# A change to a kernel

A Trainium2 kernel in raw Bass. Each change is traced through the code before it is run; then its result is given, and at the end why.

## The inputs

From the reference program:

~~~python
D_MODEL = 1024
BATCH = 1
SEQ = 1024
DEPTH = 2
GRID_W = 64
CTX_LEN = 256
ATT_HEADS = 8
ATT_KV_HEADS = 2
ATT_HEAD_DIM = 64
ATT_WIDTH = ATT_HEADS * ATT_HEAD_DIM
KV_WIDTH = ATT_KV_HEADS * ATT_HEAD_DIM
WINDOW = 128
BLOCK = 128
ROPE_BASE = 10000.0
M_HEADS = 4
M_HEAD_DIM = 128
M_WIDTH = M_HEADS * M_HEAD_DIM
CONV_K = 5
CHUNK = 128
N_DIR = 2
MIX_WIDTH = ATT_WIDTH + M_WIDTH
EPS = 1e-6
SPLIT_SIZES = (ATT_WIDTH, KV_WIDTH, KV_WIDTH, ATT_WIDTH, M_WIDTH, M_WIDTH, M_WIDTH, M_WIDTH, M_WIDTH, N_DIR * M_HEADS, N_DIR * M_HEADS)
IN_COLS = 2 * ATT_WIDTH + 2 * KV_WIDTH + 5 * M_WIDTH + 2 * N_DIR * M_HEADS
DEPTH_2 = 1
MIX_WIDTH_2 = D_MODEL
N_MIXERS = 4
GROUP_WIDTH = MIX_WIDTH_2 // N_MIXERS
ATT_HEADS_2 = 4
ATT_VDIM = GROUP_WIDTH // ATT_HEADS_2
ATT_QK = ATT_VDIM // 2
Q_BLOCK = 128
CONV_WIDTH = 31
CONV_GROUPS = 4
FNET_GROUPS = 4
SGU_CHUNK = 128
SGU_GROUPS = 4
D_FF = 4 * D_MODEL
A_COLS = 3 * GROUP_WIDTH
B_COLS = 2 * GROUP_WIDTH
C_COLS = GROUP_WIDTH
def setup_inputs(seed=0):
    out = dict(first_inputs(seed))
    for name, value in second_inputs(seed + 1).items():
        if name != "x":
            out[name + "_2"] = value
    return out
def setup_inputs(seed=0):
    import zlib
    import numpy as np
    out = dict(_drawn_inputs(seed))
    spreads = {}
    factors = {'norm_g': 4.315, 'conv_b': 24.695, 'sink': 8.0, 'head_g': 5.747}
    for name, (base, spread) in spreads.items():
        noise = np.random.default_rng([zlib.crc32(name.encode()), seed]).standard_normal(out[name].shape)
        drawn = base * np.exp(spread * noise) if base else spread * noise
        out[name] = __import__('jax').numpy.asarray(drawn.astype(out[name].dtype))
    for name, factor in factors.items():
        out[name] = (out[name] * factor).astype(out[name].dtype)
    return out
~~~

## The kernel

This version passes the check below. Parts that the changes do not touch are left out, as marked.

~~~python
from contextlib import ExitStack
import numpy as np
import concourse.bass as bass
from concourse import mybir
F32 = mybir.dt.float32
BF16 = mybir.dt.bfloat16
F16 = mybir.dt.float16
F32R = mybir.dt.float32r
ACT = mybir.ActivationFunctionType
ALU = mybir.AluOpType
AX_X = mybir.AxisListType.X
P = 128
D_MODEL = 1024
KT = D_MODEL // P
SEQ, CTX = 1024, 256
NX, NC = SEQ // P, CTX // P
NTOK = SEQ + CTX
NTILE = NX + NC
DEPTH = 2
HEADS, KV, DH = 8, 2, 64
# ... lines 21 to 25 left out
WIN = 3 * P
NKEY = WIN + CTX
# ... lines 28 to 40 left out
class Chain:
    def __init__(self, sem):
        self.sem, self.base, self.n = sem, 0, 0
    def start(self, base):
        self.base, self.n = base, 0
    def __call__(self, eng, ins):
        ins.then_inc(self.sem, 1)
        self.n += 1
        eng.wait_ge(self.sem, self.base + self.n)
def host_constants():
# ... lines 51 to 100 left out
    rows, four = np.arange(P)[:, None, None], np.arange(4)[None, :, None]
# ... lines 102 to 113 left out
def host_layout(inputs):
    f = np.float32
    def rows(w):
        return w.reshape(w.shape[0] // P, P, w.shape[1]).transpose(1, 0, 2)
# ... lines 118 to 120 left out
    def spread(v):
        return np.broadcast_to(v[None], (P,) + v.shape)
# ... lines 123 to 134 left out
    o["conv_w"] = cols(i["conv_w"]).transpose(0, 1, 3, 2)
    gate = np.zeros((36, DEPTH, 2), f)
    for d in range(2):
        for n in range(2):
# ... lines 139 to 157 stand in the diff
    blocks = (np.concatenate([hg[:, 0:P], ha[:, 0:P], hg[:, P:], ha[:, P:]], 1), np.concatenate([hc, hv], 1),
              np.concatenate([hu, hvv], 1), np.concatenate([hq, hk], 1))
    o["w_in2"] = np.stack([rows(b) for b in blocks])
    o["w_out2"] = np.stack([rows(b) for b in np.split(two["w_out"], 2, 1)])
    o["w_up"] = np.stack([rows(b) for b in np.split(two["w_up"], D_FF // FG, 1)])
    o["w_down"] = np.stack([rows(b) for b in np.split(two["w_down"], D_FF // FG, 0)])
    o["lam"] = spread(np.stack([two[n] for n in ("lam_q1", "lam_k1", "lam_q2", "lam_k2")]))
    o["subln_g"] = np.tile(two["subln_g"], 2)[:, None]
    o["norm1_g"], o["norm2_g"], o["final_g2"] = cols(two["norm1_g"]), cols(two["norm2_g"]), spread(i["final_g_2"])
# ... lines 167 to 179 left out
def build(nc, A, out):
    with ExitStack() as ctx:
        def sb(name, shape, dt=F32):
            return ctx.enter_context(nc.sbuf_tensor(f"{name}_sb", shape, dt))
        ident = sb("ident", [P, P])
# ... lines 185 to 188 left out
        ident_bf = sb("ident_bf", [P, P], BF16)
# ... lines 190 to 200 left out
        sink = sb("sink", [P, DEPTH, HEADS])
# ... lines 202 to 209 left out
        lsum = sb("lsum", [P, 2, HEADS])
# ... lines 211 to 213 left out
        recip = sb("recip", [P, 2, HEADS])
# ... lines 215 to 218 left out
        XH, XL, V_TM, TW, TS = 0, 10240, 20480, 22016, 38400
        QT, KR, CST, ROWS, TRIG, ROPE, ACC = 26112, 31232, 33920, 36504, 39064, 41112, 42904
# ... lines 221 to 226 left out
        def part(at, *shape):
            n = int(np.prod(shape))
            assert at + n <= ARENA, (at, shape)
            return shaped(arena[:, at:at + n], shape)
        def rounded(name, at, *shape):
            n = int(np.prod(shape))
            assert at + n <= ARENA, (at, shape)
            return shaped(nc.alloc_sbuf_tensor_at(f"{name}_sb", [P, n], F32R, offset=arena_at + 4 * at)[:, :], shape)
# ... lines 235 to 240 left out
        v_tm = part(V_TM, NTILE + 2, P)
# ... lines 242 to 257 left out
        q_t = part(QT, 4, NTILE, P)
        q_flat = part(QT, 4, NTOK)
        k_raw = part(KR, P + KV * NTOK)
# ... lines 261 to 265 left out
        acc = part(ACC, 1292)
        mqk_st = [part(ACC + 1292 + NTOK * u, NTOK) for u in range(2)]
        row_hl = [rounded(f"row_hl{n}", ROWS + NTOK * n, NTOK) for n in range(2)]
# ... lines 269 to 280 stand in the diff
        dec_y = [part(XL + 6152 + 512 * d, MH, P) for d in range(2)]
        p_t = [part(XL + 7176 + 512 * d, MH, P) for d in range(2)]
        q_w = [part(XL + 8200 + 512 * d, MH, P) for d in range(2)]
        k_w = [part(XL + 9224 + 512 * d, MH, P) for d in range(2)]
        qk_ring = [[part(TW + 2048 * d + 1024 * u, 2 * MH, P) for u in range(2)] for d in range(2)]
        mv_ring = [[part(CST + 384 + 1032 * d + 516 * u, MH, MD + 1) for u in range(2)] for d in range(2)]
        w_out = part(QT, KT, D_MODEL)
        mix_st = [part(XL + 5120 + 1024 * u, KT, P) for u in range(2)]
        x_new = [part(XL + 7168 + 1024 * u, D_MODEL) for u in range(2)]
# ... lines 290 to 297 left out
        gate, gate_c, final_g = part(ACC, D_MODEL), part(ACC + 1024, D_MODEL), part(ACC + 1024, D_MODEL)
        sq_junk = part(ROWS, D_MODEL)
        sq_last = part(ROWS + 1024, D_MODEL)
        ps = ctx.enter_context(nc.psum_tensor("ps", [P, 8, 512], F32))
# ... lines 302 to 386 left out
        def first_block_layer(l, block, sems):
            def sem(name):
                sems.append(nc.alloc_semaphore(name=f"{name}_{l}"))
                return sems[-1]
            def sem_per_layer(name):
                return {l: sem(name)}
# ... lines 393 to 405 left out
            ada_own = ada_sems("own", 4) if l == 0 else None
            ada_after = ada_sems("after", 2) if l < DEPTH - 1 else None
# ... lines 408 to 415 left out
            pads = sem_per_layer("pads")
# ... lines 417 to 420 left out
            ft_trig, ft_mm, ft_ev, ft_rot, ft_rope_a, ft_rope, ft_conv, ft_silu = [sem_per_layer(n) for n in (
                "ft_trig", "ft_mm", "ft_ev", "ft_rot", "ft_rope_a", "ft_rope", "ft_conv", "ft_silu")]
            ft_rotfree = sem_per_layer("ft_rotfree")
            ft_az_st = sem_per_slot("ft_az_st")
            ft_chain = {l: Chain(sem("ft_chain"))}
            g_abs, g_ln, g_rows, g_exp, g_tr, g_cols = [sem_per_layer(n) for n in (
                "g_abs", "g_ln", "g_rows", "g_exp", "g_tr", "g_cols")]
            g_chain = {l: Chain(sem("g_chain"))}
            g_act_chain = {l: Chain(sem("g_act_chain"))}
            a_mask = sem_per_layer("a_mask")
# ... lines 431 to 438 stand in the diff
                "m_s", "m_k", "m_m", "m_w", "m_y", "m_d", "m_kw", "m_qs", "m_p", "m_num", "m_del", "m_c", "m_h", "m_init")]
            m_chain = {l: Chain(sem("m_chain"))}
            m_inv = sem_per_layer("m_inv")
            m_sel_ld, m_zero, m_high, m_rows = sem("m_sel_ld"), sem("m_zero"), sem("m_high"), sem("m_rows")
            p_w, p_fg = sem_per_layer("p_w"), sem_per_layer("p_fg")
            p_x, p_o, p_z, p_store = [sem_per_slot(n) for n in ("p_x", "p_o", "p_z", "p_store")]
# ... lines 445 to 458 stand in the diff
            def tm_products():
                made = []
                for b in range(4):
                    for t in range(NTILE if b >= 2 else layer_tiles(l)):
                        made.append((b, t))
# ... lines 464 to 475 left out
            def _(sp):
# ... lines 477 to 479 left out
                def load_main(of, s, bufs, k):
# ... lines 481 to 483 left out
                    sp.dma_start(bufs[k % n], A["w_ada"][of, k][:, 0:2 * D_MODEL]).then_inc(s["ld"][k % n], 16)
                def load_gate(of, s, bufs, k):
                    sp.wait_ge(s["use"], KT + max(0, k - 1))
                    sp.dma_start(bufs[k % 2], A["w_ada"][of, k][:, 2 * D_MODEL:]).then_inc(s["ld"][k % 2], 16)
# ... lines 488 to 503 left out
                def norm_tm(l):
# ... lines 505 to 518 left out
                    for i, (b, t) in enumerate(made):
# ... lines 520 to 524 left out
                        if t == 0 and b == 3:
                            sp.wait_ge(tm_mm, i)
                            for n in (1, 2):
                                sp.dma_start(ft_raw[n % 2], A["w_ft"][l, n - 1]).then_inc(ft_w[l][n % 2], 16)
# ... lines 529 to 532 left out
                def ft(l):
# ... lines 534 to 536 left out
                    for n in range(3, F_TILES):
                        sp.wait_ge(ft_mm[l], n - 1)
                        sp.dma_start(ft_raw[n % 2], A["w_ft"][l, n - 1]).then_inc(ft_w[l][n % 2], 16)
                def attention(l):
                    sp.wait_ge(ft_silu[l], 8)
                    sp.dma_start(wmask, A["wmask"].bitcast(BF16)).then_inc(a_mask[l], 16)
                    for u in range(2):
                        sp.wait_ge(ft_az_st[l][u], 16 * 2)
                    def load_az(b, u):
                        sp.dma_start(az_st[u], az_dram[l][:, :, b, :].rearrange("j p n -> p j n")).then_inc(a_az[l][u], 16)
# ... lines 547 to 550 left out
                    with sp.Fori(0, NX // 2 - 1) as i:
                        for u in range(2):
                            sp.wait_ge(a_out[l], 2 * i + u + 1)
                            load_az(2 * i + u + 2, u)
                    if l < DEPTH - 1:
                        for t in range(NX, NTILE):
                            sp.wait_ge(a_out[l], t - 1)
                            load_az(t, t % 2)
                def mlstm(l):
# ... lines 560 to 564 left out
                    def step(j, tiles, outputs, next_tile, next_outputs):
# ... lines 566 to 571 left out
                        if j == 1:
                            sp.wait_ge(a_out[l], nt)
                            sp.dma_start(w_out, A["w_out"][l]).then_inc(p_w[l], 16)
                    mlstm_steps(step, nt > NX)
                def output(l):
                    nt = layer_tiles(l)
                    if l == DEPTH - 1:
                        sp.dma_start(final_g, A["final_g"]).then_inc(p_fg[l], 16)
# ... lines 580 to 630 left out
            def _(pe):
# ... lines 632 to 708 left out
                def ft(l):
# ... lines 710 to 749 left out
                    for n, row in enumerate((row_a, row_w, row_b)):
                        for t in range(NTILE):
                            mm = pe.transpose(ps[:, n, 36 * t:36 * t + 36], row[:, t * P:(t + 1) * P], ident[0:36, 0:36])
# ... lines 753 to 755 left out
                    mm.then_inc(g_tr[l], 1)
                def attention(l):
                    pe.wait_ge(g_cols[l], 4)
# ... lines 759 to 778 stand in the diff
                        n = 0
                        for bank, tiles, copied, done in zip((4, 5), turned(n_win), (a_t_dve, a_t_act), (a_t, a_t2)):
                            if not isinstance(s, int) or s > 0:
                                pe.wait_ge(copied[l], s)
                            for at in range(tiles):
# ... lines 784 to 806 stand in the diff
                        for h in range(HEADS):
                            turn(s0 + h, h, n_win)
                            if h + 2 < HEADS:
                                scores(s0 + h + 2, b, u, h + 2, n_win)
# ... lines 811 to 830 stand in the diff
                    pe.wait_ge(m_init[l], 1)
                    pe.wait_ge(m_high, 3)
                    pe.wait_ge(m_rows, 2)
# ... lines 834 to 961 left out
            def _(dve):
                def bcast(col, n):
                    return col.unsqueeze(2).to_broadcast([col.shape[0], col.shape[1], n])
                def setup():
# ... lines 966 to 969 left out
                    dve.tensor_copy(ident_bf[:, :], ident[:, :]).then_inc(setup_dve, 1)
                    dve.tensor_scalar(neg_sink[:, :, :], sink[:, :, :], -1.0, None, ALU.mult).then_inc(setup_dve, 1)
                def rows_of(s, of, rows, bias, bank):
                    dve.memset(rows, 0.0).then_inc(s["row"], 1)
# ... lines 974 to 976 left out
                    for j in range(4):
                        at = slice(32 * j, 32 * j + 2)
                        dve.tensor_tensor(rows[at, :], ps[at, bank, :], bias[at, 0, :], ALU.add).then_inc(s["row"], 1)
                def columns_of(s, of, bank):
# ... lines 981 to 986 left out
                    dve.scalar_tensor_tensor(out=mod_scale[:, :, :], in0=mod[:, :, KT:2 * KT], scalar=1.0,
                                             in1=norm_g[:, of, :].unsqueeze(1).to_broadcast([P, 2, KT]), op0=ALU.add, op1=ALU.mult).then_inc(s["mod"], 1)
# ... lines 989 to 994 left out
                def scale_rows(t):
                    c = t % 8
                    dve.wait_ge(nt_sq, t + 1)
                    dve.tensor_scalar(stat[:, 1, c:c + 1], stat[:, 0, c:c + 1], 1.0 / D_MODEL, EPS, ALU.mult, ALU.add).then_inc(nt_ms, 1)
                    dve.wait_ge(nt_rs, t + 1)
                    dve.tensor_scalar(xt[t % 3], xt[t % 3], stat[:, 2, c:c + 1], None, ALU.mult).then_inc(nt_xs, 1)
                def low_tm(b):
                    dve.wait_ge(tm_w_hi, b + 1)
                    dve.tensor_tensor(tm_lo[b], tm_raw[b], tm_hi[b].bitcast(F32), ALU.subtract).then_inc(tm_w_lo, 1)
# ... lines 1004 to 1011 left out
                def norm_tm(l):
# ... lines 1013 to 1025 left out
                    def low(p):
                        dve.wait_ge(nt_hi, p + 1)
                        dve.tensor_tensor(xn_lo[:, :, 2 * p:2 * p + 2, :].rearrange("p k t n -> p k (t n)"), xm[p % 2],
                                          xn_hi[:, :, 2 * p:2 * p + 2, :].rearrange("p k t n -> p k (t n)").bitcast(F32), ALU.subtract).then_inc(nt_lo, 1)
# ... lines 1030 to 1086 left out
                    dve.memset(v_tm[:, NX + 1, :], 0.0).then_inc(pads[l], 1)
# ... lines 1088 to 1103 left out
                def low_ft(n):
                    u = n % 2
                    dve.wait_ge(ft_w_hi, n)
                    dve.tensor_tensor(ft_lo[u], ft_raw[u], ft_hi[u].bitcast(F32), ALU.subtract).then_inc(ft_w_lo, 1)
# ... lines 1108 to 1212 left out
                def attention(l):
                    ch, fin = a_chain[l], a_fin[l]
                    def head_max(s, u, h, n_win):
                        dve.wait_ge(a_s[l], s + 1)
                        r = h % 2
                        at = ps_flat[:, 1024 * r + P:1024 * r + P + NKEY] if n_win else ps[:, 2 * r + 1, 0:CTX]
                        ch.start(s)
# ... lines 1220 to 1239 stand in the diff
                        later = not isinstance(b, int) or b > 0
# ... lines 1241 to 1248 stand in the diff
                                head_max(s0 + h + 2, 1 - u, h + 2 - HEADS, next_win)
                            if h == HEADS - 3:
# ... lines 1251 to 1261 stand in the diff
                        dve.wait_ge(m_high, n + 1)
                        dve.tensor_tensor(row_hl[n][64:100, :], (row_m, row_i)[n], row_hl[n][0:36, :].bitcast(F32), ALU.subtract).then_inc(m_rows, 1)
                    def rows(g):
                        return slice(g * DH, (g + 1) * DH)
                    def split_keys(g):
                        own, other, at = rows(g), rows(1 - g), slice(P + g * NTOK, P + (g + 1) * NTOK)
                        dve.tensor_copy(k_hi[other, at], k_raw[own, at])
                        dve.wait_ge(a_kh[l], g + 1)
                        dve.tensor_tensor(k_lo[other, at], k_raw[own, at], k_hi[own, at].bitcast(F32), ALU.subtract).then_inc(a_kl[l], 1)
# ... lines 1271 to 1299 stand in the diff
                    dve.memset(c_state, 0.0).then_inc(m_init[l], 1)
                    def before(n, d, tile):
                        c = n - 2 * (NTILE - nt)
# ... lines 1303 to 1323 left out
                    def denominators(n, d, tile):
# ... lines 1325 to 1332 left out
                        dve.reciprocal(den[:, d, 3, :], den[:, d, 2, :]).then_inc(m_inv[l], 1)
# ... lines 1334 to 1356 left out
                def output(l):
                    nt = layer_tiles(l)
                    def heads_norm(t, u):
# ... lines 1360 to 1367 left out
                        dve.tensor_tensor(h_n.rearrange("p (h v) -> p h v", h=MH), h_g[u].rearrange("p (h v) -> p h v", h=MH),
                                          bcast(stat[:, 2, 0:MH], MD), ALU.mult).then_inc(p_hn[l], 1)
                    def residual(t, u, gate):
# ... lines 1371 to 1379 left out
                        if l == DEPTH - 1:
                            dve.wait_ge(f_sq, t + 1)
                            dve.tensor_scalar(stat[:, 1, 4:5], stat[:, 0, 4:5], 1.0 / D_MODEL, EPS, ALU.mult, ALU.add).then_inc(f_ms, 1)
# ... lines 1383 to 1407 left out
            def _(act):
# ... lines 1409 to 1412 left out
                def high_tm(b):
                    act.wait_ge(tm_w[b], 16)
                    act.activation(tm_hi[b], tm_raw[b], ACT.Copy).then_inc(tm_w_hi, 1)
                def high_ft(n):
                    u = n % 2
                    act.wait_ge(ft_w[l][u], 16 * ((n + 1) // 2))
                    act.activation(ft_hi[u], ft_raw[u], ACT.Copy).then_inc(ft_w_hi, 1)
                def norm_tm(l):
# ... lines 1421 to 1425 left out
                    def keep(t):
                        act.wait_ge(nt_tr, t + 1)
                        act.activation(x_hat[:, 0:4, t, :], ps[:, 2 * (t % 2), :].rearrange("p (k n) -> p k n", k=4), ACT.Copy).then_inc(nt_ev_act, 1)
                    def high(p):
                        act.wait_ge(nt_mod, p + 1)
                        act.activation(xn_hi[:, :, 2 * p:2 * p + 2, :].rearrange("p k t n -> p k (t n)"), xm[p % 2], ACT.Copy).then_inc(nt_hi, 1)
# ... lines 1432 to 1488 left out
                def ft(l):
# ... lines 1490 to 1492 left out
                    act.activation(row_b, ps_flat[64:100, 0:NTOK], ACT.Copy).then_inc(ft_ev[l], 1)
                    def raw(r, n, u, ntok):
# ... lines 1495 to 1497 left out
                        act.activation(cst[u][:, 0:ntok], ps_flat[:, 1536 * u:1536 * u + ntok], ACT.Copy).then_inc(ft_ev[l], 1)
# ... lines 1499 to 1525 left out
                    def taps_in(c, u, ntok):
# ... lines 1527 to 1531 left out
                        act.activation(cst[u][:, 2:2 + SEQ], ps_flat[:, 1536 * u:1536 * u + SEQ], ACT.Copy).then_inc(ft_ev[l], 1)
# ... lines 1533 to 1550 left out
                def attention(l):
                    def exps(s, u, h, n_win):
                        act.wait_ge(a_nm[l], s + 1)
                        r, n = h % 2, n_win + CTX
                        at = ps_flat[:, 1024 * r + P:1024 * r + P + NKEY] if n_win else ps[:, 2 * r + 1, 0:CTX]
                        act.activation(prob[r][:, 0:n], at, ACT.Exp, bias=neg_max[:, u, h:h + 1], scale=DH ** -0.5,
                                       accum_out=lsum[:, u, h:h + 1]).then_inc(a_e[l], 1)
                    def query_block(b, u, n_win, next_win):
                        s0 = HEADS * b
# ... lines 1560 to 1566 stand in the diff
                            elif next_win is not None:
                                exps(s0 + h + 2, 1 - u, h + 2 - HEADS, next_win)
                            if h == HEADS - 2:
                                act.wait_ge(a_sink[l], b + 1)
                                act.activation(sink_e[:, u, :], sink_e[:, u, :], ACT.Exp).then_inc(a_sink_e[l], 1)
                    act.wait_ge(ft_silu[l], 8)
                    for g in range(KV):
                        own, at = slice(g * DH, (g + 1) * DH), slice(P + g * NTOK, P + (g + 1) * NTOK)
# ... lines 1575 to 1581 stand in the diff
                        act.wait_ge(m_k[l], n + 1)
                        if not isinstance(n, int) or n >= 2:
                            act.wait_ge(m_del[l], n - 1)
                        w_col = cols[:, 1].rearrange("p t r -> p (t r)")
                        for h in range(MH):
                            ins = act.activation(k_w[d][:, h, :], ps[:, 3, h * P:(h + 1) * P], ACT.Copy,
# ... lines 1588 to 1593 left out
                    def divide(n, d, tile):
                        act.wait_ge(m_inv[l], n - 2 * (NTILE - nt) + 1)
                        for h in range(MH):
                            num = ps[:, 4 + h // 2, (MD + 1) * (h % 2):(MD + 1) * (h % 2) + MD]
                            ins = act.activation(h_dir[d][:, tile, h * MD:(h + 1) * MD], num, ACT.Copy, scale=den[:, d, 3, h:h + 1])
                        ins.then_inc(m_h[l], 1)
# ... lines 1600 to 1663 left out
            def _(pool):
# ... lines 1665 to 1671 left out
                def ft(l):
# ... lines 1673 to 1680 left out
                    rope(0, N_K, 1)
                    rope(1, N_Q, 0)
                    rope(2, N_Q + 1, 1)
# ... lines 1684 to 1706 stand in the diff
                        pool.wait_ge(a_qh[l], 2 * b + 2)
                        if b == 6:
                            pool.wait_ge(m_sel_ld, 16)
                            pool.tensor_copy(sel_hl[0:100, :, :], sel_raw[0:100, :, :]).then_inc(m_high, 1)
                            pool.wait_ge(m_high, 3)
                        elif b % 2 == 0:
                            zeros = v_tm[32:64, 0:1, :].to_broadcast([32, NTILE, P])
                            pool.tensor_copy(row_hl[n][32:64, :].rearrange("p (t n) -> p t n", n=P), zeros).then_inc(m_zero, 1)
# ... lines 1715 to 1718 left out
                def output(l):
# ... lines 1720 to 1726 left out
                    def attended(t, u):
                        pool.wait_ge(p_mm[l], t - 1)
                        pool.tensor_copy(mix_st[u][:, 0:4, :], att_t[:, :, t, :]).then_inc(p_att[l], 1)
                    def heads(t, u):
# ... lines 1731 to 1765 left out
        def second_block(number, block, sems):
            def sem(name):
                sems.append(nc.alloc_semaphore(name=f"{name}_{number}"))
# ... lines 1769 to 1825 left out
            def _(sp):
                def load_x(t, u):
                    if not isinstance(t, int) or t >= 2:
                        sp.wait_ge(x_ld[u], 8 * (t - u) if not isinstance(t, int) else 16 * (t // 2))
                    sp.dma_start(x_res[:, t, :], x_dram[DEPTH][t]).then_inc(x_ld[u], 16)
# ... lines 1831 to 1885 left out
            def _(pe):
# ... lines 1887 to 1933 left out
                def attention():
                    pe.wait_ge(qk_ev, 4)
                    for n in range(8):
# ... lines 1937 to 1941 left out
                        rows = slice(32 * (n % 4), 32 * (n % 4) + 32)
# ... lines 1943 to 1971 left out
                    def values(s, b, h):
                        pe.wait_ge(d_t_act, s + 1)
                        if h == 0 and (not isinstance(b, int) or b > 0):
                            pe.wait_ge(d_o, b)
                        for n in range(NX):
                            mm = pe.matmul(ps[:, 6, DH * h:DH * (h + 1)], w_t[h % 2][:, n, :], v2_tm[:, n, DH * h:DH * (h + 1)],
                                           start=n == 0, stop=n == NX - 1)
                        mm.then_inc(d_pv, 1)
                    def turn_out(b):
                        pe.wait_ge(d_on, b + 1)
                        for j in range(2):
                            mm = pe.transpose(ps[:, 7, j * P:(j + 1) * P], o_tm[:, j * P:(j + 1) * P], ident[:, :])
                        mm.then_inc(d_att, 1)
                    def query_block(b, u):
                        last, first = isinstance(b, int) and b == NX - 1, isinstance(b, int) and b == 0
# ... lines 1987 to 2101 left out
                def mlp():
# ... lines 2103 to 2119 left out
                    def down(g, u, hi=w_down_hi, lo=w_down_lo):
                        pe.wait_ge(dn_lo, g + 1)
                        pe.wait_ge(h_low, FT * g + FT)
                        for t in range(NX):
                            for c in range(2):
# ... lines 2125 to 2127 left out
                                at, cols, rows = ps[:, 4 + (2 * t + c) % 4, :], slice(512 * c, 512 * (c + 1)), slice(t * P, (t + 1) * P)
# ... lines 2129 to 2150 left out
            def _(dve):
                def bcast(col, n):
                    return col.unsqueeze(2).to_broadcast([col.shape[0], col.shape[1], n])
# ... lines 2154 to 2165 left out
                def gain(n, g, t, u, dst):
                    s = norm_sems[n]
                    dve.wait_ge(s["tr"], t + 1)
                    dve.tensor_tensor(dst[:, 4:8, bass.ts(t, P)], ps[:, 2 * u + 1, :].rearrange("p (k n) -> p k n", k=4),
                                      bcast(g[:, 4:8], P), ALU.mult).then_inc(s["ev_dve"], 1)
# ... lines 2171 to 2197 left out
                def attention():
                    ch, fin = d_chain, d_fin
# ... lines 2200 to 2233 left out
                    def query_block(b, u):
                        for h in range(4):
                            s = 4 * b + h
                            last = isinstance(b, int) and b == NX - 1
# ... lines 2238 to 2360 left out
            def _(act):
# ... lines 2362 to 2441 left out
                def attention():
# ... lines 2443 to 2458 left out
                    def query_block(b, u):
                        for h in range(4):
                            s = 4 * b + h
                            last = isinstance(b, int) and b == NX - 1
# ... lines 2463 to 2634 left out
~~~

## The check

Each version is built for the chip and then run in the instruction-level simulator with its race detector on. The run must end, and the outputs must be finite and agree with the reference within bounds. A version can fail by a data race, a semaphore race, a deadlock, NaN or inf, wrong values, a read of memory that it has not written, or a refusal by the build. The simulator fills memory that was never written with NaN and refuses most reads of bytes that still belong to an earlier tile. The race detector takes semaphore waits and drains, with what follows from them, as order. Queue order serves between TensorE's matmuls and transposes, except in the row-tile case below; on another engine it does not order a compute instruction's write after an earlier compute instruction's read, whatever the distance. It also counts as data races, when nothing orders them, two engines on one PSUM bank and 32-partition quadrant, reads included; two matmuls from different row tiles of one tiling mode into one bank and quadrant; and two Pool instructions in which different Q7 cores both read or both write the same 16 partitions, the cores being counted from each operand's start partition. A wait on an engine's compute instruction covers its earlier compute instructions. Most reads of SBUF or PSUM bytes last written under another tensor's name are refused, padding included.

## Change 1, to the kernel above

~~~diff
--- before.py
+++ after.py
@@ -139,19 +139,22 @@
             at = 2 * MH * n + MH * d
             gate[32 * d:32 * d + MH, :, n] = i["gate_b"][:, at:at + MH].T
     o["gate_b"] = gate
-    o["sink"], o["final_g"] = spread(i["sink"]), spread(i["final_g"])
+    o["sink"] = spread(i["sink"].reshape(DEPTH, KV, HEADS // KV).transpose(0, 2, 1).reshape(DEPTH, HEADS))
+    o["final_g"] = spread(i["final_g"])
     cut = np.cumsum((HEADS * DH, KV * DH, KV * DH, HEADS * DH, MW, MW, MW, MW, MW, 2 * MH, 2 * MH))
     w_tm, w_ft = [[] for _ in TM_WIDTH], []
     for w in i["w_in"]:
         aq, ak, av, az, mq, mk, mv, mo, mz, mi, mf, _ = np.split(w, cut, 1)
         for kept, m in zip(w_tm, (mz, mo, mv[:, 0:3 * MD], np.concatenate([mv[:, 3 * MD:], av, mi, mf], 1))):
             kept.append(rows(m))
-        q = [np.concatenate([aq[:, DH * j:DH * (j + 1)], aq[:, DH * (j + 4):DH * (j + 5)]], 1) for j in range(4)]
-        w_ft.append(np.stack([rows(m) for m in [ak] + q + sum([np.split(m, 4, 1) for m in (az, mq, mk)], [])]))
+        q, z = [[np.concatenate([m[:, DH * j:DH * (j + 1)], m[:, DH * (j + 4):DH * (j + 5)]], 1) for j in range(4)] for m in (aq, az)]
+        w_ft.append(np.stack([rows(m) for m in [ak] + q + z + sum([np.split(m, 4, 1) for m in (mq, mk)], [])]))
     for b, kept in enumerate(w_tm):
         o[f"w_tm{b}"] = np.stack(kept)
     o["w_ft"] = np.stack(w_ft)
-    o["w_out"] = np.stack([rows(w) for w in i["w_out"]])
+    heads = i["w_out"][:, 0:HEADS * DH].reshape(DEPTH, KV, HEADS // KV, DH, D_MODEL).transpose(0, 2, 1, 3, 4)
+    paired = np.concatenate([heads.reshape(DEPTH, HEADS * DH, D_MODEL), i["w_out"][:, HEADS * DH:]], 1)
+    o["w_out"] = np.stack([rows(w) for w in paired])
     two = {k[:-2]: v[0] for k, v in i.items() if k.endswith("_2") and k != "final_g_2"}
     w = two["w_in"]
     hq, hk, hv, ha, hg, hc, hu, hvv = np.split(w, 8, 1)
@@ -269,12 +272,11 @@
         sel_raw, sel_hl = part(ROWS + 4 * NTOK, 2 * MH, P), rounded("sel_hl", ROWS + 4 * NTOK, 2 * MH, P)
         att_t = part(XH, 4, NTILE, P)
         prob = [part(XH + 5120 + NKEY * u, NKEY) for u in range(2)]
-        prob_t = [part(XH + 6400 + NKEY * u, NKEY // P, P) for u in range(2)]
-        q_hl = [rounded(f"q_hl{g}", XH + 7680 + 512 * g, 4, P) for g in range(KV)]
+        prob_t = [[part(XL + 3776 + NKEY * (2 * u + g), NKEY // P, P) for g in range(KV)] for u in range(2)]
+        q_hl = [[rounded(f"q_hl{u}{g}", XH + 6400 + 1024 * u + 512 * g, 4, P) for g in range(KV)] for u in range(2)]
         az_st = [part(XH + 8704 + 512 * u, 4, P) for u in range(2)]
         k_hi = rounded("k1_hi", XL, P + KV * NTOK)
         k_lo = rounded("k1_lo", KR, P + KV * NTOK)
-        att_tm = part(XL + 2688, HEADS, DH)
         wmask = part(XL + 3200, 3 * WIN // 2).bitcast(BF16).rearrange("p (b k) -> p b k", b=3)
         h_dir = [part(XH + 5120, NTILE, MW), part(XL, NTILE, MW)]
         c_state = part(XL + 5120, 2 * MH, MD + 1)
@@ -431,8 +433,8 @@
             a_az = sem_per_slot("a_az")
             a_q, a_s, a_nm, a_e, a_t, a_t_act, a_t_dve, a_pv = [sem_per_layer(n) for n in (
                 "a_q", "a_s", "a_nm", "a_e", "a_t", "a_t_act", "a_t_dve", "a_pv")]
-            a_sink, a_sink_e, a_att, a_att_tr, a_out = [sem_per_layer(n) for n in (
-                "a_sink", "a_sink_e", "a_att", "a_att_tr", "a_out")]
+            a_sink, a_sink_e, a_inv, a_spread, a_gated, a_out = [sem_per_layer(n) for n in (
+                "a_sink", "a_sink_e", "a_inv", "a_spread", "a_gated", "a_out")]
             a_qh, a_kh, a_kl, a_k, a_t2 = [sem_per_layer(n) for n in ("a_qh", "a_kh", "a_kl", "a_k", "a_t2")]
             a_chain, a_fin = {l: Chain(sem("a_chain"))}, {l: Chain(sem("a_fin"))}
             m_s, m_k, m_m, m_w, m_y, m_d, m_kw, m_qs, m_p, m_num, m_del, m_c, m_h, m_init = [sem_per_layer(n) for n in (
@@ -445,14 +447,9 @@
             p_sig, p_sum, p_hg, p_sq, p_ms, p_rs, p_hn, p_hz, p_tr, p_ev, p_att, p_mm, p_gated, p_new = [sem_per_layer(n) for n in (
                 "p_sig", "p_sum", "p_hg", "p_sq", "p_ms", "p_rs", "p_hn", "p_hz", "p_tr", "p_ev", "p_att", "p_mm", "p_gated", "p_new")]
             f_sq, f_ms, f_rs, f_x = [sem(n) for n in ("f_sq", "f_ms", "f_rs", "f_x")] if l == DEPTH - 1 else 4 * [None]
-            def query_blocks(eng, body):
+            def query_blocks(body):
                 nt = layer_tiles(l)
-                for b in range(2):
-                    body(b, b, WIN, WIN)
-                with eng.Fori(1, NX // 2 - 1) as i:
-                    for u in range(2):
-                        body(2 * i + u, u, WIN, WIN)
-                for b in range(NX - 2, nt):
+                for b in range(nt):
                     body(b, b % 2, WIN if b < NX else 0, None if b == nt - 1 else WIN if b + 1 < NX else 0)
             def turned(n_win):
                 return (2, 3) if n_win else (1, 1)
@@ -759,20 +756,21 @@
                     pe.wait_ge(ft_rope[l], 5)
                     pe.wait_ge(a_mask[l], 16)
                     def scores(s, b, u, h, n_win):
-                        r, j, g = h % 2, h % 4, h // 4
+                        j, g = h // 2, h % 2
                         if j == 0:
                             pe.wait_ge(a_q[l], 2 * b + g + 1)
                             if isinstance(b, int) and b == 0:
                                 pe.wait_ge(a_k[l], g + 1)
+                        q = q_hl[u][g][:, j, :]
                         if n_win:
                             win, edge = bass.ds(b * P + g * NTOK, WIN), isinstance(b, int) and (b > 0) + (b == NX - 1)
-                            pe.matmul(ps[:, 2 * r, P:512], q_hl[g][:, j, :], k_hi[:, win], start=True, stop=False)
-                            pe.matmul(ps[:, 2 * r, P:512], q_hl[g][:, j, :], k_lo[:, win], start=False, stop=False)
-                            pe.matmul(ps[:, 2 * r, P:512], ident_bf[:, :], wmask[:, edge if isinstance(b, int) else 1, :],
+                            pe.matmul(ps[:, 2 * g, P:512], q, k_hi[:, win], start=True, stop=False)
+                            pe.matmul(ps[:, 2 * g, P:512], q, k_lo[:, win], start=False, stop=False)
+                            pe.matmul(ps[:, 2 * g, P:512], ident_bf[:, :], wmask[:, edge if isinstance(b, int) else 1, :],
                                       start=False, stop=True)
                         ctx = slice(P + g * NTOK + SEQ, P + (g + 1) * NTOK)
-                        pe.matmul(ps[:, 2 * r + 1, 0:CTX], q_hl[g][:, j, :], k_hi[:, ctx], start=True, stop=False)
-                        pe.matmul(ps[:, 2 * r + 1, 0:CTX], q_hl[g][:, j, :], k_lo[:, ctx], start=False, stop=True)\
+                        pe.matmul(ps[:, 2 * g + 1, 0:CTX], q, k_hi[:, ctx], start=True, stop=False)
+                        pe.matmul(ps[:, 2 * g + 1, 0:CTX], q, k_lo[:, ctx], start=False, stop=True)\
                             .then_inc(a_s[l], 1)
                     def turn(s, h, n_win):
                         pe.wait_ge(a_e[l], s + 1)
@@ -784,23 +782,25 @@
                                 mm = pe.transpose(ps[:, bank, at * P:(at + 1) * P], prob[h % 2][:, n * P:(n + 1) * P], ident[:, :])
                                 n += 1
                             mm.then_inc(done[l], 1)
-                    def values(s, b, h, n_win):
-                        pe.wait_ge(a_t_act[l], s + 1)
-                        pe.wait_ge(a_t_dve[l], s + 1)
-                        g, n_all = h // 4, (n_win + CTX) // P
+                    def values(b, j, n_win):
+                        pe.wait_ge(a_t_act[l], HEADS * b + 2 * j + 2)
+                        pe.wait_ge(a_t_dve[l], HEADS * b + 2 * j + 2)
+                        n_all = (n_win + CTX) // P
                         for n in range(n_all):
                             tile = b + n if n < n_win // P else NX + 2 + n - n_win // P
-                            mm = pe.matmul(ps[:, 6, DH * h:DH * (h + 1)], prob_t[h % 2][:, n, :],
-                                           v_tm[:, tile, g * DH:(g + 1) * DH], start=n == 0, stop=n == n_all - 1)
+                            for g in range(KV):
+                                mm = pe.matmul(ps[DH * g:DH * (g + 1), 6, P * j:P * (j + 1)], v_tm[:, tile, g * DH:(g + 1) * DH],
+                                               prob_t[j % 2][g][:, n, :], start=n == 0, stop=n == n_all - 1)
                         mm.then_inc(a_pv[l], 1)
-                    def turn_out(b):
-                        pe.wait_ge(a_att[l], b + 1)
+                    def spread_inverse(b, u):
+                        pe.wait_ge(a_inv[l], b + 1)
                         if not isinstance(b, int) or b > 0:
                             pe.wait_ge(a_out[l], b)
-                        att = att_tm.rearrange("p h d -> p (h d)")
                         for j in range(4):
-                            mm = pe.transpose(ps[:, 7, j * P:(j + 1) * P], att[:, j * P:(j + 1) * P], ident[:, :])
-                        mm.then_inc(a_att_tr[l], 1)
+                            for g in range(KV):
+                                column = recip[:, u, 2 * j + g:2 * j + g + 1].to_broadcast([P, DH])
+                                mm = pe.matmul(ps[DH * g:DH * (g + 1), 7, P * j:P * (j + 1)], column, ident[:, :], start=True, stop=True)
+                        mm.then_inc(a_spread[l], 1)
                     def query_block(b, u, n_win, next_win):
                         s0 = b * HEADS
                         later = not isinstance(b, int) or b > 0
@@ -811,20 +811,20 @@
                             elif next_win is not None:
                                 scores(s0 + h + 2, b + 1, 1 - u, h + 2 - HEADS, next_win)
                             if h == 1 and later:
-                                pe.wait_ge(a_att[l], b)
-                            if h > 0:
-                                values(s0 + h - 1, b, h - 1, n_win)
-                            elif later:
-                                values(s0 - 1, b - 1, HEADS - 1, 0 if isinstance(b, int) and b > NX else WIN)
+                                values(b - 1, 3, 0 if isinstance(b, int) and b > NX else WIN)
                             if h == 2 and later:
-                                turn_out(b - 1)
+                                spread_inverse(b - 1, 1 - u)
+                            if h == 3 and later:
+                                pe.wait_ge(a_gated[l], b)
+                            if h >= 3 and h % 2:
+                                values(b, h // 2 - 1, n_win)
                     scores(0, 0, 0, 0, WIN)
                     scores(1, 0, 0, 1, WIN)
                     pe.wait_ge(gt_ev, 1)
-                    query_blocks(pe, query_block)
+                    query_blocks(query_block)
                     last = layer_tiles(l) - 1
-                    values(HEADS * last + HEADS - 1, last, HEADS - 1, WIN if last < NX else 0)
-                    turn_out(last)
+                    values(last, 3, WIN if last < NX else 0)
+                    spread_inverse(last, last % 2)
                 def mlstm(l):
                     nt = layer_tiles(l)
                     pe.wait_ge(a_out[l], nt)
@@ -1220,20 +1220,20 @@
                         ch(dve, dve.tensor_reduce(row_max[:, u, h:h + 1], at, AX_X, ALU.max, negate=True))
                         dve.tensor_scalar(neg_max[:, u, h:h + 1], row_max[:, u, h:h + 1], DH ** -0.5, neg_sink[:, l, h:h + 1],
                                           ALU.mult, ALU.min).then_inc(a_nm[l], 1)
-                    def divide(b, u):
-                        fin.start(2 * b)
+                    def invert(b, u):
+                        fin.start(b)
                         dve.wait_ge(a_sink_e[l], b + 1)
                         fin(dve, dve.tensor_tensor(lsum[:, u, :], lsum[:, u, :], sink_e[:, u, :], ALU.add))
-                        fin(dve, dve.reciprocal(recip[:, u, :], lsum[:, u, :]))
-                        dve.wait_ge(a_pv[l], HEADS * b + HEADS)
-                        if not isinstance(b, int) or b > 0:
-                            dve.wait_ge(a_att_tr[l], b)
-                        dve.tensor_tensor(att_tm, ps[:, 6, :].rearrange("p (h d) -> p h d", h=HEADS), bcast(recip[:, u, :], DH), ALU.mult)\
-                            .then_inc(a_att[l], 1)
+                        dve.reciprocal(recip[:, u, :], lsum[:, u, :]).then_inc(a_inv[l], 1)
                     def gate_out(b, u):
-                        dve.wait_ge(a_att_tr[l], b + 1)
+                        dve.wait_ge(a_pv[l], 4 * b + 4)
                         dve.wait_ge(a_az[l][u], (8 * (b - u) if not isinstance(b, int) else 16 * (b // 2)) + 16)
-                        dve.tensor_tensor(att_t[:, :, b, :], ps[:, 7, :].rearrange("p (j n) -> p j n", j=4), az_st[u], ALU.mult)\
+                        dve.tensor_tensor(att_t[:, :, b, :], ps[:, 6, :].rearrange("p (j n) -> p j n", j=4), az_st[u], ALU.mult)\
+                            .then_inc(a_gated[l], 1)
+                    def divide(b):
+                        dve.wait_ge(a_spread[l], b + 1)
+                        dve.wait_ge(a_gated[l], b + 1)
+                        dve.tensor_tensor(att_t[:, :, b, :], att_t[:, :, b, :], ps[:, 7, :].rearrange("p (j n) -> p j n", j=4), ALU.mult)\
                             .then_inc(a_out[l], 1)
                     def query_block(b, u, n_win, next_win):
                         s0 = HEADS * b
@@ -1241,8 +1241,10 @@
                         for h in range(HEADS):
                             dve.wait_ge(a_t[l], s0 + h + 1)
                             n = turned(n_win)[0]
-                            dve.tensor_copy(prob_t[h % 2][:, 0:n, :], ps[:, 4, 0:n * P].rearrange("p (n q) -> p n q", n=n))\
+                            dve.tensor_copy(prob_t[h // 2 % 2][h % 2][:, 0:n, :], ps[:, 4, 0:n * P].rearrange("p (n q) -> p n q", n=n))\
                                 .then_inc(a_t_dve[l], 1)
+                            if h == 2 and later:
+                                gate_out(b - 1, 1 - u)
                             if h + 2 < HEADS:
                                 head_max(s0 + h + 2, u, h + 2, n_win)
                             elif next_win is not None:
@@ -1251,11 +1253,9 @@
                                 dve.wait_ge(a_nm[l], s0 + HEADS)
                                 dve.tensor_tensor(sink_e[:, u, :], neg_max[:, u, :], sink[:, l, :], ALU.add).then_inc(a_sink[l], 1)
                             if h == 0 and later:
-                                divide(b - 1, 1 - u)
-                            if h == 3 and later:
-                                gate_out(b - 1, 1 - u)
-                            if h % 4 == 3 and next_win is not None:
-                                split_queries(b + 1, h // 4)
+                                invert(b - 1, 1 - u)
+                            if h == 4 and later:
+                                divide(b - 1)
                             if isinstance(b, int) and b == NX - 1 and h in (4, 5):
                                 low_rows(h - 4)
                     def low_rows(n):
@@ -1271,29 +1271,24 @@
                         if g == 0:
                             dve.wait_ge(a_kl[l], 1)
                             dve.tensor_tensor(k_lo[own, at], k_raw[own, at], k_hi[own, at].bitcast(F32), ALU.subtract).then_inc(a_k[l], 1)
-                    def split_queries(b, g):
-                        dve.wait_ge(a_qh[l], 2 * b + g + 1)
-                        dve.tensor_tensor(q_hl[g][rows(1 - g), :, :], q_t[rows(g), :, b, :], q_hl[g][rows(g), :, :].bitcast(F32), ALU.subtract)\
-                            .then_inc(a_q[l], 1)
                     dve.wait_ge(ft_silu[l], 8)
                     for k in (k_hi, k_lo):
                         dve.tensor_scalar(k[:, 0:P], ident[:, :], 0.0, None, ALU.mult)
-                    split_queries(0, 0)
                     split_keys(0)
                     spread_gates(l)
                     head_max(0, 0, 0, WIN)
                     head_max(1, 0, 1, WIN)
-                    split_queries(0, 1)
                     split_keys(1)
-                    query_blocks(dve, query_block)
+                    query_blocks(query_block)
                     last = layer_tiles(l) - 1
-                    divide(last, last % 2)
+                    invert(last, last % 2)
                     gate_out(last, last % 2)
+                    divide(last)
                 def mlstm(l):
                     nt = layer_tiles(l)
                     ch = m_chain[l]
                     dve.wait_ge(a_out[l], nt)
-                    dve.wait_ge(a_pv[l], HEADS * nt)
+                    dve.wait_ge(a_spread[l], nt)
                     for d in range(2):
                         for u in range(2):
                             dve.memset(mv_ring[d][u][:, :, MD:MD + 1], 1.0)
@@ -1560,7 +1555,7 @@
                         for h in range(HEADS):
                             act.wait_ge(a_t2[l], s0 + h + 1)
                             m, n = turned(n_win)
-                            act.activation(prob_t[h % 2][:, m:m + n, :], ps[:, 5, 0:n * P].rearrange("p (n q) -> p n q", n=n), ACT.Copy)\
+                            act.activation(prob_t[h // 2 % 2][h % 2][:, m:m + n, :], ps[:, 5, 0:n * P].rearrange("p (n q) -> p n q", n=n), ACT.Copy)\
                                 .then_inc(a_t_act[l], 1)
                             if h + 2 < HEADS:
                                 exps(s0 + h + 2, u, h + 2, n_win)
@@ -1575,7 +1570,7 @@
                         act.activation(k_hi[own, at], k_raw[own, at], ACT.Copy).then_inc(a_kh[l], 1)
                     exps(0, 0, 0, WIN)
                     exps(1, 0, 1, WIN)
-                    query_blocks(act, query_block)
+                    query_blocks(query_block)
                 def mlstm(l):
                     nt = layer_tiles(l)
                     def weigh_keys(n, d, tile):
@@ -1684,23 +1679,25 @@
                     rope(3, N_Q + 2, 0)
                     rope(4, N_Q + 3, 1)
                 def attention(l):
-                    def round_queries(b):
+                    def split_queries(b):
                         for g in range(KV):
-                            if not isinstance(b, int) or b > 0:
-                                pool.wait_ge(a_s[l], HEADS * (b - 1) + 4 * g + 4)
-                            own = slice(g * DH, (g + 1) * DH)
-                            pool.tensor_copy(q_hl[g][own, :, :], q_t[own, :, b, :]).then_inc(a_qh[l], 1)
+                            if b >= 2:
+                                pool.wait_ge(a_s[l], HEADS * (b - 2) + 7 + g)
+                            own, other, q = slice(g * DH, (g + 1) * DH), slice((1 - g) * DH, (2 - g) * DH), q_hl[b % 2][g]
+                            pool.tensor_copy(q[own, :, :], q_t[own, :, b, :]).then_inc(a_qh[l], 1)
+                            pool.wait_ge(a_qh[l], 2 * b + g + 1)
+                            pool.tensor_tensor(q[other, :, :], q_t[own, :, b, :], q[own, :, :].bitcast(F32), ALU.subtract).then_inc(a_q[l], 1)
                     pool.wait_ge(ft_rope[l], 5)
                     pool.wait_ge(ft_mm[l], F_TILES)
-                    round_queries(0)
+                    split_queries(0)
                     own, at = slice(DH, P), slice(P + NTOK, P + 2 * NTOK)
                     pool.wait_ge(a_kh[l], 2)
                     pool.wait_ge(a_kl[l], 2)
                     pool.tensor_tensor(k_lo[own, at], k_raw[own, at], k_hi[own, at].bitcast(F32), ALU.subtract).then_inc(a_k[l], 1)
-                    round_queries(1)
+                    split_queries(1)
                     pool.wait_ge(g_cols[l], 4)
                     for b in range(2, layer_tiles(l)):
-                        round_queries(b)
+                        split_queries(b)
                         n = b // 2 - 1
                         if b > 6:
                             continue
~~~

### Trace

1. The hunks in order.
   - Host: permutes `sink`, the `az` columns and the attention rows of `w_out`.
   - Parts: four `prob_t` at XL+3776, four `q_hl` at XH+6400, `att_tm` gone.
   - Semaphores: `a_att`, `a_att_tr` out; `a_inv`, `a_spread`, `a_gated` in. `query_blocks` is unrolled.
   - PE: `scores` takes j = h//2, g = h%2. `values` writes transposed output to bank 6. `spread_inverse` writes bank 7.
   - DVE: `invert`, `gate_out`, `divide`; `split_queries` removed; the mLSTM wait is now on `a_spread`.
   - ACT: `prob_t` index, `query_blocks` call.
   - Pool: `split_queries` does both the rounding copy and the subtraction, incrementing `a_qh` and `a_q`.

2. Do the heads still match? New index 2j+g stands for head 4g+j. `sink` reshaped to (2,4) and transposed puts head 4g+j at 2j+g. The `z` blocks pair heads j and j+4, as `q` does. `w_out` rows come out in order j, g, d, and `att_t` tile j holds g in partitions 64g. All four agree.

3. Do the new parts fit? `prob` ends at XH+6400; `q_hl` covers 6400..8448, below `az_st` at 8704. `wmask` is 576 words, 3200..3776; `prob_t` covers XL+3776..6336. `k_hi` ends at 2688. Later users overlap `prob_t`, among them `h_dir[1]` (up to 5120), `c_state` (5120..6152) and `dec_y` (from 6152). The `c_state` memset follows `a_out` nt and `a_spread` nt, and the last `spread_inverse` is issued after the last `values`. A wait on that PE instruction covers the earlier reads. The other mLSTM writers' waits are partly left out.

4. Could the accumulation groups of bank 6 spoil each other? In `values` the two g groups interleave, writing partitions 0-63 and 64-127. The Trainium skill's PSUM page says `first_mm` clears bits per bank and written quadrant, so g=0 and g=1 stay independent. Groups of different j in one quadrant run one after another; clearing leaves their data. Shapes: stationary `v_tm` [128,64], moving `prob_t` [128,128], output [64,128]. Both use all 128 rows, so no second row tile arises.

5. Is `spread_inverse` sound? The stationary is `recip` broadcast to [128,64] and the moving operand is `ident`, giving output[m,n] = recip[n]. `recip` is finished by the DVE instruction that increments `a_inv`. For block b the count is b+1, and `fin.start(b)` with one increment per block gives b+1 as well.

6. Are `prob_t` slots overwritten early? Head 4 rewrites slot 0 after `a_t` for head 4. PE issued `values(b,0)` at h=3, before that transpose. Head 6 rewrites slot 1 after `values(b,1)` at h=5. Head 0 of the next block follows `values(b,2)` at h=7; head 2 follows `values(b-1,3)` at h=1. ACT's `a_t2` is on later PE instructions too. Ordered by the waits.

7. Can PE and DVE lock each other? At block b, PE h=1 gives `a_pv` 4b. DVE h=0 runs `invert(b-1)` from `a_sink_e` b; PE h=2 then spreads. DVE h=2 runs `gate_out(b-1)` on `a_pv` 4b, giving `a_gated` b, which PE awaits at h=3. DVE h=4 runs `divide(b-1)` on `a_spread` b. Bank 7 is protected by `a_out` b-1 before spread b-1. At the tail, `values`, `spread_inverse`, `invert`, `gate_out`, `divide` also complete. No cycle shows. Bank 6 reads finish before PE writes it again.

8. Pool reuse of `q_hl`: for b=2, g=0 the wait is `a_s` 7, meaning head 6 of block 0; for g=1 it is 8. These are the last readers of each slot. Within one g, `a_qh` 2b+g+1 orders the copy before the subtraction. All these operands start at partition 0 or 64 and are 64 rows long, so cores 0-3 keep the same 16-partition groups between them.

9. What follows `split_queries` on Pool? At b=2, the g=1 round issues the copy (`a_qh` reaches 6), the wait on 6, then `pool.tensor_tensor(q[other, :, :], ...).then_inc(a_q[l], 1)`. Here `other` = 0:64, so core 0 writes partitions 0-15, core 2 writes 32-47, core 3 writes 48-63. Then n=0, and the unchanged line `pool.wait_ge(a_qh[l], 2 * b + 2)` waits for 6. That count was met by the copy before the subtraction. It says nothing about the subtraction.

10. Next comes `pool.tensor_copy(row_hl[n][32:64, :]..., zeros)`. Output and input start at partition 32, so core 0 writes 32-47 and core 1 writes 48-63. Does anything order core 2's write in the subtraction against core 0's write in this copy? The only wait between them is `a_qh` 6; no Pool wait on `a_q` appears. The Trainium skill's GPSIMD page says consecutive Pool instructions are not a barrier between Q7 cores. Different cores therefore both write partitions 32-47 unordered, which the check counts as a data race.

11. Does it recur? At b=4 the same pair meets with `a_qh` 10. At b=6, `a_qh` 14 is likewise already met, though `m_sel_ld` and then `sel_hl[0:100]` follow. That copy has core 4 on partitions 64-79, while the g=1 subtraction reads `q_t[64:128]` with core 0 there. `m_sel_ld` is not incremented by Pool's subtraction. In the earlier form the subtraction ran on DVE, and `a_qh` 2b+2 covered every Pool query instruction; moving it to Pool removed that cover.

12. Forecast: head order, banks and waits between engines hold on the printed lines. The unordered Pool pair at b=2 in layer 0 is present on every schedule, so the race detector should report a data race there. No earlier build refusal or hang shows in the printed lines.

Verdict before the run: it fails with a data race (chance of passing: 6 in 100).

### Result

The version deadlocked.

~~~text
DeadlockException: Deadlock detected!
simulate(): machine quiescent with 45 timeline(s) still parked — deadlock:
  core 0 I-21183: parked on SemWait { wait: SyncWait { sync_type: semaphore, id: 199, ant_name: Some("a_out_0"), wait_mode: sem_ge_reg, wait_value: None, wait_reg: Some("SP_tmp_294") }, receive_overhead_ns: 0 }
  core 0 I-3017: parked on SemWait { wait: SyncWait { sync_type: semaphore, id: 203, ant_name: Some("a_k_0"), wait_mode: sem_ge_imm, wait_value: Some(2), wait_reg: None }, receive_overhead_ns: 29 }
  core 0 I-6100: parked on SemWait { wait: SyncWait { sync_type: semaphore, id: 187, ant_name: Some("a_s_0"), wait_mode: sem_ge_imm, wait_value: Some(2), wait_reg: None }, receive_overhead_ns: 7 }
[cut]
~~~

## Trying a fix

Two of the three printed waits close a loop; the list is cut after them. `a_k_0` at 2 is PE's: `scores` now takes g = h % 2, so `scores(1, 0, 0, 1, WIN)` needs g=1 keys, formerly first needed by head 4. `a_s_0` at 2 is DVE's in `head_max(1, 0, 1, WIN)`. The second `a_k` comes from Pool after `a_kl` 2, which only `split_keys(1)` gives, and DVE issues that after `head_max(1, ...)`. SP's `a_out_0` wait follows from this. `split_keys(1)` must precede that `head_max`; after `spread_gates(l)` it delays no gate work. A separate fault, named in steps 9 to 11, would then show: Pool's wait must cover the subtraction, so it moves from `a_qh` to `a_q`, with the same count.

~~~diff
--- before.py
+++ after.py
@@ -1277,7 +1277,7 @@
                     split_keys(0)
                     spread_gates(l)
+                    split_keys(1)
                     head_max(0, 0, 0, WIN)
                     head_max(1, 0, 1, WIN)
-                    split_keys(1)
                     query_blocks(query_block)
                     last = layer_tiles(l) - 1
@@ -1702,5 +1702,5 @@
                         if b > 6:
                             continue
-                        pool.wait_ge(a_qh[l], 2 * b + 2)
+                        pool.wait_ge(a_q[l], 2 * b + 2)
                         if b == 6:
                             pool.wait_ge(m_sel_ld, 16)
~~~

`split_keys(1)` needs only `a_kh` 2, which ACT gives before its first `exps`, so `a_kl` 2, `a_k` 2 and `a_s` 2 can follow. Pool now increments `a_q` once per g, making 2b+2 exactly the g=1 subtraction, before any copy that starts at partition 32 or reads `sel_raw`. No memory is added. The remaining risk lies in left-out Pool and mLSTM lines whose ordering rested on the old placement; the printed waits make a pass likely. Chance of passing: 80 in 100.

The patched version passed the check.

The pass confirms that the cycle is gone. The move of `split_keys(1)` was never run without the a_q hunk, so the race of steps 9 to 11 remains unseen. The patched version was not run on a chip. The patch cures the deadlock. It orders one thing more than the cycle required: `head_max(0, 0, 0, WIN)` now also stands behind `split_keys(1)`, though only `head_max(1, 0, 1, WIN)` had to. For b of 3 and 5 the printed lines put no copy from partition 32 and none of `sel_raw` in the same pass after the a_q wait; four lines that follow there are left out.

## Why change 1 failed

The rule comes from the code and the message: an engine runs its list in order, so a wait cannot be met by work queued behind it.

In the kernel before the change, `h // 4` kept heads 0 to 3 on g=0. The first g=1 scores came inside the first query block, and their `head_max` stood after `split_keys(1)`.

A chip would hang too (not run): the Trainium skill's hang page names an unsatisfiable set of semaphore waits as a usual cause.

The trace in hindsight. Step 7 went wrong. It asked "Can PE and DVE lock each other?" but began at "PE h=1 gives `a_pv` 4b", the steady state, and closed with "No cycle shows". The prologue was never followed, and Pool was left out of the loop. Step 1 noted the new j and g, yet no step took them into block 0. Step 12's "waits between engines hold on the printed lines" and "No earlier build refusal or hang shows in the printed lines" are therefore false. Its forecast of a reported race overlooks that the run stops in block 0, before b=2.

The Pool pair of steps 9 and 10 does break the check's stated rule by its numbers: cores 2 and 0 both write partitions 32-47. No run shows it, since the failing run stopped earlier and the patched version waits on `a_q` 2b+2 there.

To carry over. When a change makes an engine need a result earlier, as a new map of heads to key groups does, run the prologue by hand on all engines. For each early wait, find the increment and check that its engine does not first wait, directly or through another engine, for something that the waiter issues only behind that wait.
